# A change to a kernel

A Trainium2 kernel in raw Bass. Each change is traced through the code before it is run; then its result is given, and at the end why.

## The inputs

From the reference program:

~~~python
D_MODEL = 1024
BATCH = 1
SEQ = 2048
DEPTH = 1
GRID_W = 64
CTX_LEN = 256
MIX_W = D_MODEL
HEAD_DIM = 64
GDN_W = MIX_W // 2
HGRN_W = MIX_W - GDN_W
GDN_HEADS = GDN_W // HEAD_DIM
HGRN_HEADS = HGRN_W // HEAD_DIM
CONV_W = 3
CHUNK = 64
D_FF = 4 * D_MODEL
N_MOD = 6
EPS = 1e-6
LB_FLOOR = 1e-30
IN_SIZES = (3 * GDN_W, GDN_W, 4 * GDN_HEADS, HGRN_W, HGRN_W, HGRN_W, HGRN_W, HGRN_W)
N_IN = 4 * GDN_W + 4 * GDN_HEADS + 5 * HGRN_W
kernel_name = 'hybrid_gdn_hgrn2_prefix_dit'
_drawn_inputs = setup_inputs
def setup_inputs(seed: int = 0) -> dict:
    key = jax.random.key(seed)
    ks = jax.random.split(key, 20)
    nrm = lambda k, shape, s: jax.random.normal(k, shape, jnp.float32) * s
    x = nrm(ks[0], (BATCH, SEQ, D_MODEL), 1.0)
    c = nrm(ks[1], (BATCH, D_MODEL), 1.0)
    ctx = nrm(ks[2], (BATCH, CTX_LEN, D_MODEL), 1.0)
    c_ctx = nrm(ks[3], (D_MODEL,), 1.0)
    w_mod = nrm(ks[4], (DEPTH, D_MODEL, N_MOD * D_MODEL), D_MODEL ** -0.5)
    b_mod = nrm(ks[5], (DEPTH, N_MOD * D_MODEL), 0.02)
    norm1_g = 1.0 + nrm(ks[6], (DEPTH, D_MODEL), 0.05)
    norm2_g = 1.0 + nrm(ks[7], (DEPTH, D_MODEL), 0.05)
    w_in = nrm(ks[8], (DEPTH, D_MODEL, N_IN), D_MODEL ** -0.5)
    conv_w = nrm(ks[9], (DEPTH, CONV_W, 3 * GDN_W), CONV_W ** -0.5)
    a_log = jnp.log(jax.random.uniform(ks[10], (DEPTH, 2, GDN_HEADS), jnp.float32, 1.0, 16.0))
    dt_bias = jnp.log(jnp.expm1(jax.random.uniform(ks[11], (DEPTH, 2, GDN_HEADS), jnp.float32, 1e-3, 1e-1)))
    gdn_norm_g = 1.0 + nrm(ks[12], (DEPTH, HEAD_DIM), 0.05)
    hgrn_norm_g = 1.0 + nrm(ks[13], (DEPTH, HEAD_DIM), 0.05)
    lb_logits = nrm(ks[14], (DEPTH, 2, HGRN_W), 0.5)
    w_out = nrm(ks[15], (DEPTH, MIX_W, D_MODEL), MIX_W ** -0.5)
    w_mlp1 = nrm(ks[16], (DEPTH, D_MODEL, D_FF), D_MODEL ** -0.5)
    w_mlp2 = nrm(ks[17], (DEPTH, D_FF, D_MODEL), D_FF ** -0.5)
    final_g = 1.0 + nrm(ks[18], (D_MODEL,), 0.05)
    return {'x': x, 'c': c, 'ctx': ctx, 'c_ctx': c_ctx, 'w_mod': w_mod, 'b_mod': b_mod,
            'norm1_g': norm1_g, 'norm2_g': norm2_g, 'w_in': w_in, 'conv_w': conv_w,
            'a_log': a_log, 'dt_bias': dt_bias, 'gdn_norm_g': gdn_norm_g, 'hgrn_norm_g': hgrn_norm_g,
            'lb_logits': lb_logits, 'w_out': w_out, 'w_mlp1': w_mlp1, 'w_mlp2': w_mlp2, 'final_g': final_g}
def setup_inputs(seed=0):
    import zlib
    import numpy as np
    out = dict(_drawn_inputs(seed))
    spreads = {}
    factors = {'ctx': 6.992, 'c_ctx': 5.646, 'gdn_norm_g': 3.738, 'hgrn_norm_g': 4.815}
    for name, (base, spread) in spreads.items():
        noise = np.random.default_rng([zlib.crc32(name.encode()), seed]).standard_normal(out[name].shape)
        drawn = base * np.exp(spread * noise) if base else spread * noise
        out[name] = __import__('jax').numpy.asarray(drawn.astype(out[name].dtype))
    for name, factor in factors.items():
        out[name] = (out[name] * factor).astype(out[name].dtype)
    return out
~~~

## The kernel

This version passes the check below. Parts that the changes do not touch are left out, as marked.

~~~python
from contextlib import ExitStack
import numpy as np
import concourse.bass as bass
from concourse import mybir
from concourse.alu_op_type import AluOpType as ALU
F32 = mybir.dt.float32
F32R = mybir.dt.float32r
I32 = mybir.dt.int32
ACT = mybir.ActivationFunctionType
AX_X = mybir.AxisListType.X
ds = bass.ds
P = 128
# ... lines 13 to 15 left out
TOK = CTX + SEQ
HD = 64
HEADS = 8
PAIRS = HEADS // 2
GRID_W = 64
ROWS = SEQ // GRID_W
CH = 64
NCH = TOK // CH
# ... lines 24 to 29 left out
TB = 512
# ... lines 31 to 35 left out
K_INCL, K_EYE, K_L1T, K_LV, K_SEL, K_LAST = 3, 4, 5, 6, 16, 18
# ... lines 37 to 71 left out
def prime(eng, *sems):
    for s in sems:
        eng.sem_inc(s, 1)
M_SHIFT1, M_GATE1, M_SHIFT2, M_GATE2, M_XSHIFT = 0, 16, 24, 40, 48
def phase_front(nc, e):
# ... lines 77 to 80 left out
    with nc.cleanup_on_exit(), ExitStack() as ctx:
        def sb(n, s, dt=F32):
            return ctx.enter_context(nc.sbuf_tensor(n, s, dt))
        def sem(n):
            return nc.alloc_semaphore(name="n_" + n)
# ... lines 86 to 365 left out
def phase_project(nc, e):
    with ExitStack() as ctx:
        def sb(n, s, dt=F32):
            return ctx.enter_context(nc.sbuf_tensor(n, s, dt))
        def sem(n):
            return ctx.enter_context(nc.semaphore(n))
# ... lines 372 to 443 left out
        with nc.Block() as block:
            @block.sync
            def _(sp):
# ... lines 447 to 467 left out
                def store(m):
# ... lines 469 to 471 left out
                    for h in range(2):
                        d = e.skqv[t % 2 * HD:(t % 2 + 1) * HD, :, t // 2 * 2 + (1, 0, 2)[k] * PAIRS + h, :]
                        r = y[h * HD:(h + 1) * HD, :].rearrange("p (c t) -> p c t", t=CH)
                        sp.dma_start(d[:, 0:NCH, :], r).then_inc(y_out[m % 2], 16)
                        sp.dma_start(d[:, NCH:NCH + CCH, :], r[:, 0:CCH]).then_inc(y_out[m % 2], 16)
# ... lines 477 to 556 left out
            def _(pool):
# ... lines 558 to 563 left out
                for x in range(MC * KT):
# ... lines 565 to 579 left out
                    if k == KT - 1:
                        pool.sem_inc(m_acc, 1)
# ... lines 582 to 584 left out
            def _(act):
# ... lines 586 to 591 left out
                nc.scalar.activation(whi[:, 0].rearrange("p k (q r) -> p k q r", q=4),
                                     raw[:, 0, :, 0:AB_W].unsqueeze(2).to_broadcast([P, KT, 4, AB_W]), ACT.Copy).then_inc(w_hi, 1)
# ... lines 594 to 604 left out
                act.sem_inc(ab_a, 5)
# ... lines 606 to 639 left out
                for m in range(QKV):
# ... lines 641 to 661 left out
                    if m >= QK:
                        act.wait_ge(act_y, 5 * m + 5)
                        act.sem_inc(y_ready[m % 2], 1)
                def one_kind(kind, col, has, b):
                    bl = blocks_of(has)
                    n = len(bl)
                    with act.Fori(0, TILES // 2) as i:
                        for u in range(2):
# ... lines 670 to 698 left out
                            act.sem_inc(act_y, n)
                            if kind in ("ga", "hv", "gb"):
                                act.sem_inc(y_ready[u], 1)
                walk(one_kind)
            @block.vector
            def _(dve):
# ... lines 705 to 724 left out
                dve.memset(m[:, 0:AL:CH], 0.0).then_inc(ab_d, 1)
# ... lines 726 to 728 left out
                dve.memset(m[:, 0:AL:CH], 1.0).then_inc(ab_d, 1)
                dve.memset(m[:, CH - 1:AL:CH], 0.0).then_inc(ab_d, 1)
# ... lines 731 to 753 left out
                for m in range(QKV):
                    split(m % 2, m + 3)
                    conv(m, 0)
                    if 1 <= m <= QK:
# ... lines 758 to 760 left out
                        dve.sem_inc(y_ready[(m - 1) % 2], 1)
# ... lines 762 to 771 left out
                def one_kind(kind, col, has, b):
                    with dve.Fori(0, TILES // 2) as i:
                        for u in range(2):
# ... lines 775 to 777 left out
                            if kind in ("hff", "hfb"):
# ... lines 779 to 786 left out
                                dve.sem_inc(y_ready[u], 1)
                            if kind == "hq":
# ... lines 789 to 791 left out
                                dve.sem_inc(y_ready[u], 1)
# ... lines 793 to 799 left out
Q_GAM, Q_CN, Q_BETA, Q_KDEC, Q_EG, Q_EGO, Q_REST = range(7)
def at(i, n0, per, c):
    return n0 * per + c if i is None else i * per + (n0 * per + c)
# ... lines 803 to 812 left out
        last = dve.tensor_tensor_scan(sc[HD:P, h, a + 1:b], f[HD:P, h, a:b - 1], one[1], 1.0, ALU.mult, ALU.mult)
# ... lines 814 to 835 left out
def phase_gdn(nc, e):
    with nc.cleanup_on_exit(), ExitStack() as ctx:
        def sb(n, s, dt=F32):
            return ctx.enter_context(nc.sbuf_tensor(n, s, dt))
        def sem(n):
            return nc.alloc_semaphore(name=n)
        W = [2, PAIRS, CH]
        msk = sb("g_msk", [P, K_PAIR + 1 - K_INCL, P])
        rows = sb("g_rows", [72, 8, P])
        colq = sb("g_colq", [P, 7, NCH, 2, PAIRS])
        glq = sb("g_glq", [P, NCH, 2 * PAIRS])
# ... lines 847 to 853 stand in the diff
        kd, z, vn, o1, o, s, s1 = (sb("g_" + n, [P, *W]) for n in ("kd", "z", "vn", "o1", "o", "s", "s1"))
        carry = sb("g_carry", [1, 8])
        pa, pc, pb, pd = (ctx.enter_context(nc.psum_tensor("g_p" + n, [P, 2, *W], F32)) for n in "acbd")
        const_in, rows_in, turned, prep, prep_a = (sem("g_" + n) for n in ("const", "rows_in", "turned", "prep", "prep_a"))
        kqa_in, kvb_in, qb_in, grow_in, o_out, go = (sem("g_" + n) for n in ("kqa_in", "kvb_in", "qb_in", "grow_in", "oout", "go"))
        kkq_done, kv_turned, ks_done, qs_done = sem("g_kkq"), sem("g_kv"), sem("g_ks"), sem("g_qs")
        k_turned = sem("g_kt")
        tz_done, kdvn_done, amvn_done = sem("g_tz"), sem("g_kdvn"), sem("g_amvn")
        tx_done, pa_done, pred_done = sem("g_tx"), sem("g_pa"), sem("g_pred")
        tx_clear = sem("g_txc")
        tx2_done, pa2_done, pred2_done = sem("g_tx2"), sem("g_pa2"), sem("g_pred2")
        tx_ready, tx2_ready, tx_rest = sem("g_txr"), sem("g_txr2"), sem("g_txrest")
        nn_ready, tt_half, tt_init, am_ready, kd_ready = sem("g_nn"), sem("g_tth"), sem("g_tti"), sem("g_am"), sem("g_kd")
# ... lines 867 to 873 stand in the diff
        def wide(k):
            return slot(k).rearrange("p (g t) -> p g t", g=2).unsqueeze(2).to_broadcast([P, *W])
        def heads_first(t):
            return t.rearrange("p g (w y) t -> p y (g w) t", y=2)
# ... lines 878 to 883 left out
        def replace(eng, t, src, l):
            n = edge(l)
            for g in range(2):
                to = t[:, :, 2 * g:2 * g + 2, :].rearrange("p y w t -> p y (w t)")
                new = banks(src)[:, :, (2 * P + n) * g:(2 * P + n) * g + P]
                where = msk[:, K_LV + 2 * l + g - K_INCL:K_LV + 2 * l + g - K_INCL + 1, :].to_broadcast([P, 2, P]).bitcast(I32)
# ... lines 890 to 892 left out
        def col(t):
            return t.unsqueeze(3).to_broadcast([P, *W])
# ... lines 895 to 898 left out
        def steps(eng, first, body):
            first()
            body(None, 0, True, False, True)
            with eng.Fori(0, NCH - 2) as i:
                body(i, 1, True, True, True)
            body(None, NCH - 1, True, True, False)
            body(None, NCH, False, True, False)
        def steps_by_two(eng, first, body):
            first()
            body(None, 0, True, False, True)
            with eng.Fori(0, (NCH - 2) // 2) as i:
                body(i, 1, True, True, True)
                body(i, 2, True, True, True)
            body(None, NCH - 1, True, True, False)
            body(None, NCH, False, True, False)
        def by_two(i, n0, per, c):
            return n0 * per + c if i is None else i * (2 * per) + (n0 * per + c)
        def chunks(i, n):
            if i is None:
                return n, NCH + CCH - 1 - n
            return i + n, i * (-1) + (NCH + CCH - 1 - n)
        with nc.Block() as block:
            @block.sync
            def _(sp):
                prime(sp, o_out)
                def load_rows(i, n):
                    for g in range(2):
                        v = e.sgam[g][ds(chunks(i, n)[g], 1)].rearrange("c (a h) t -> h c a t", h=2)
                        for h in range(2):
                            sp.dma_start(grow[h * HD:(h + 1) * HD, g:g + 1],
                                         v[h].unsqueeze(0).to_broadcast([HD, 1, PAIRS, CH])).then_inc(grow_in, 16)
                def load_kqa(i, n):
                    for g in range(2):
                        src = e.skqv[:, ds(chunks(i, n)[g], 1), 0:2 * PAIRS]
                        sp.dma_start(kqa[:, g].rearrange("p (c j) a t -> p c (j a t)", c=1),
# ... lines 934 to 947 left out
                def first():
# ... lines 949 to 958 left out
                    sp.wait_ge(d_ready, 1)
                    load_rows(None, 1)
                def body(i, n):
                    if i is not None or n < NCH - 2:
                        sp.wait_ge(d_ready, at(i, n, 1, 2))
                        load_rows(i, n + 2)
                    if i is not None or n < NCH:
                        sp.wait_ge(kkq_done, at(i, n, 1, 1))
                        load_kqa(i, n + 1)
                    if i is not None or n > 1:
                        store(i, n - 2)
                    if i is not None or n < NCH:
                        if i is not None or n:
                            sp.wait_ge(ks_done, at(i, n, 1, 0))
                        load_kvb(i, n)
                        if i is not None or n:
                            sp.wait_ge(qs_done, at(i, n, 1, 0))
                        load_qb(i, n)
# ... lines 977 to 988 left out
                sp.wait_ge(o_out, 32 * NCH + 1)
            @block.tensor
            def _(pe):
                def to_tokens(out, l, r, straight=True):
                    for g in range(2):
                        for w in range(2):
                            for b in range(2):
                                for h in range(2):
                                    y = w if straight else w ^ h
                                    last = nc.tensor.matmul(out(halves(h), b, 2 * g + y), l(halves(b), g, 2 * w + h),
                                                            r(halves(b), g, 2 * w + h), start=True, stop=True)
                    return last
# ... lines 1001 to 1046 left out
                def part(t, first, second):
                    def view(r, y, a):
                        at = (first, second)[a // 2] + a % 2 * CH
                        return banks(t)[r, y, at:at + CH]
# ... lines 1051 to 1055 left out
                def side(t, w):
                    return lambda r, g, a: t[r, g, w, a, :]
                def chan(t, j):
                    return lambda r, g, a: t[r, g, j, a, :]
# ... lines 1060 to 1067 left out
                def first():
                    warm(4)
                    pe.wait_ge(rows_in, 16 * 8)
                    for j in range(8):
                        last = nc.tensor.transpose(
                            (pa, pc)[j // 4][:, 0].rearrange("p w a t -> p (w a t)")[:, 72 * (j % 4):72 * (j % 4) + 72],
# ... lines 1074 to 1078 left out
                    tot = pa[:, 1].rearrange("p w a t -> p (w a t)")
                    for d in range(2):
                        nc.tensor.matmul(tot[:, 144 * d:144 * d + 144], slot(K_SEL + d), colq[:, Q_GAM, :, d, :], start=True, stop=True)
                    nc.tensor.matmul(pc[:, 1].rearrange("p w a t -> p (w a t)")[:, 0:288], slot(K_PAIR),
                                     colq[:, Q_BETA], start=True, stop=True)
                    for d in range(2):
                        for h in range(2):
                            n = 2 * d + h
                            for b in range(2):
                                last = nc.tensor.matmul(
                                    pb[halves(b), 0].rearrange("p w a t -> p (w a t)")[:, 72 * n:72 * n + 72],
                                    slot(K_LAST + d)[:, halves(h)], colq[:, Q_GAM, :, d, b::2], start=True, stop=True)
                    last.then_inc(turned, 1)
                    warm(2)
                    pe.wait_ge(prep, 5)
                    pe.wait_ge(prep_a, 1)
                    gram(None, 0)
                    warm(3)
# ... lines 1097 to 1113 stand in the diff
                        turn(turned_at(pa, l), inverse(tt))
                        to_channels(straight(pa, l), tile(nn), inverse(tt)).then_inc(tx_done, 1)
                    def grown(l):
                        pe.wait_ge(tx_ready, at(i, n, 3, l + 1))
                        pe.wait_ge(tx_rest, at(i, n, 3, l + 1))
                        pe.sem_inc(go, 1)
                        to_tokens(straight(pa, l), by_head(turned_at(txs, l)), by_head(straight(txs, l))).then_inc(pa_done, 1)
                    def late_product(l):
                        pe.wait_ge(pred2_done, at(i, m, 3, l - 2))
                        pe.wait_ge(nn2_ready, at(i, m, 1, 1))
                        pe.sem_inc(go, 1)
                        turn(turned_at(pc, l), inverse(tt2))
                        to_channels(straight(pc, l), tile(nn2), inverse(tt2)).then_inc(tx2_done, 1)
                    def late_grown(l):
                        pe.wait_ge(tx2_ready, at(i, m, 2, l - 2))
                        pe.sem_inc(go, 1)
                        to_tokens(straight(pc, l), by_head(turned_at(txs2, l)), by_head(straight(txs2, l))).then_inc(pa2_done, 1)
                    def handed_grown():
                        pe.wait_ge(tx_ready, at(i, n, 3, 3))
# ... lines 1133 to 1138 stand in the diff
                        pe.wait_ge(kvb_in, at(i, n, 32, 32))
                        if c:
                            pe.wait_ge(o1_ready, at(i, m, 1, 1))
                        pe.sem_inc(go, 1)
                        turn(side(pd, 0), chan(kvb, 0), 1).then_inc(k_turned, 1)
                    def turn_values():
                        if c:
                            pe.wait_ge(vn_ready, at(i, m, 1, 1))
                        pe.sem_inc(go, 1)
                        turn(side(pb, 1), chan(kvb, 1)).then_inc(kv_turned, 1)
                    def ks():
                        pe.wait_ge(s_ready, at(i, m, 1, 1))
                        pe.wait_ge(o_ready, at(i, m, 1, 1))
                        pe.sem_inc(go, 1)
                        to_tokens(side(pb, 0), chan(kvb, 0), of_state).then_inc(ks_done, 1)
                    def qs():
                        pe.wait_ge(z_ready, at(i, m, 1, 1))
                        pe.wait_ge(qb_in, at(i, m, 32, 32))
                        pe.sem_inc(go, 1)
                        to_tokens(side(pd, 0), tile(qb), of_state, False).then_inc(qs_done, 1)
                    def tz():
                        pe.wait_ge(pred2_done, at(i, m, 3, 3))
# ... lines 1161 to 1166 stand in the diff
                    def amvn():
                        pe.wait_ge(amb_ready, at(i, m, 1, 1))
                        pe.wait_ge(vn_ready, at(i, m, 1, 1))
                        pe.sem_inc(go, 1)
                        back(side(pb, 0), tile(amb), tile(vn)).then_inc(amvn_done, 1)
# ... lines 1172 to 1195 left out
                    if c:
                        qs()
                        late_grown(4)
                    if a:
# ... lines 1200 to 1215 stand in the diff
                    body(i, 1, True, True, True)
                body(None, NCH, False, True, False)
            @block.scalar
            def _(act):
                at = by_two
                def distances(i, n):
                    act.wait_ge(d_ready, at(i, n, 1, 1))
                    nc.scalar.activation(dd[:, :, :, :], dd[:, :, :, :], ACT.Abs).then_inc(abs_ready, 1)
                def decays(i, n):
                    act.wait_ge(abs_ready, at(i, n, 1, 1))
                    if i is not None or n:
                        act.wait_ge(nn_ready, at(i, n, 1, 0))
                    nc.scalar.activation(ee[:, :, :, :], dd[:, :, :, :], ACT.Exp, scale=-1.0).then_inc(exp_ready, 1)
                def first():
                    act.dma_start(msk[:, :, :], e.consts[:, K_INCL:K_PAIR + 1, :]).then_inc(const_in, 16)
                    for g in range(2):
                        act.dma_start(kqa[:, g].rearrange("p (c j) a t -> p c (j a t)", c=1),
# ... lines 1233 to 1254 left out
                def body(i, n, a, c, pre):
                    m = n - 1
                    def take(l):
                        act.wait_ge(tx_done, at(i, n, 3, l + 1))
                        nc.scalar.activation(needed(txs[:, 0:1], l), needed(pa[:, 0:1], l), ACT.Copy).then_inc(tx_ready, 1)
                    def late_take(l):
                        act.wait_ge(tx2_done, at(i, m, 2, l - 2))
                        nc.scalar.activation(needed(txs2[:, :], l), needed(pc[:, :], l), ACT.Copy).then_inc(tx2_ready, 1)
                    def keep_am():
                        act.wait_ge(am_ready, at(i, n, 1, 1))
                        if c:
                            act.wait_ge(amvn_done, at(i, n, 1, 0))
                        src = am[n % 2]
                        nc.scalar.activation(amb[:, :, 0:2, :], src[:, :, 0:2, :], ACT.Copy)
                        nc.scalar.activation(amb[halves(1), :, 2:4, :], src[halves(0), :, 2:4, :], ACT.Copy)
                        nc.scalar.activation(amb[halves(0), :, 2:4, :], src[halves(1), :, 2:4, :], ACT.Copy).then_inc(amb_ready, 1)
                    def hand_nn():
                        act.wait_ge(nn_ready, at(i, n, 1, 1))
                        if c:
                            act.wait_ge(tx2_done, at(i, m, 2, 2))
                        nc.scalar.activation(nn2[:, :, :, :], nn[:, :, :, :], ACT.Copy).then_inc(nn2_ready, 1)
                    def hand_tt():
                        act.wait_ge(pred_done, at(i, n, 2, 2))
                        if c:
                            act.wait_ge(tz_done, at(i, m, 1, 1))
                        nc.scalar.activation(tt2[:, :, :, :], tt[:, :, :, :], ACT.Copy).then_inc(tt2_ready, 1)
                    if a:
                        take(0)
                    if c:
                        late_take(3)
                    if pre:
                        distances(i, n + 1)
                        decays(i, n + 1)
                    if a:
                        take(1)
                    if c:
                        late_take(4)
                    if a:
                        hand_nn()
                        take(2)
                    if a:
                        hand_tt()
                        keep_am()
                steps_by_two(act, first, body)
            @block.gpsimd
            def _(pool):
                def gaps(i, n):
                    nc.gpsimd.tensor_copy(cola[:, :, :, :].unsqueeze(2), colq[:, 0:3, ds(i + n if i is not None else n, 1)])\
                        .then_inc(cola_ready, 1)
                    pool.wait_ge(cola_ready, at(i, n, 1, 1))
                    pool.wait_ge(grow_in, at(i, n, 64, 64))
# ... lines 1306 to 1318 stand in the diff
                def take_colb(i, n):
                    st = i + n if i is not None else n
                    nc.gpsimd.tensor_copy(colb[:, :, :, :].unsqueeze(2), colq[:, Q_KDEC:Q_REST, ds(st, 1)])
                    nc.gpsimd.tensor_copy(glb[:, :, :].rearrange("p g (o s) -> p o (g s)", o=1),
                                          glq[:, ds(st, 1)]).then_inc(colb_ready, 1)
                def first():
                    nc.gpsimd.memset(s[:, :, :, :], 0.0).then_inc(s_ready, 1)
                    nc.gpsimd.memset(txs[:, :, :, :, :], 0.0)
                    nc.gpsimd.memset(txs2[:, :, :, :, :], 0.0).then_inc(tx_clear, 1)
                    pool.wait_ge(prep, 5)
                    pool.wait_ge(const_in, 16)
# ... lines 1330 to 1346 stand in the diff
                        pool.wait_ge(colb_ready, at(i, m, 1, 1))
# ... lines 1348 to 1353 stand in the diff
                            pool.wait_ge(s1_ready, at(i, m, 1, 1))
                        take_colb(i, n)
                steps(pool, first, body)
            @block.vector
# ... lines 1358 to 1378 stand in the diff
                    for y, k in ((pa, Q_GAM), (pc, Q_BETA)):
                        v = y[:, 0].rearrange("p w a t -> p (w a t)")
                        for d in range(2):
# ... lines 1382 to 1387 left out
                    tot = pa[:, 1].rearrange("p w a t -> p (w a t)")
                    for d in range(2):
                        near = tot[:, 144 * d:144 * d + 144].rearrange("p (c a) -> p c a", a=PAIRS)
# ... lines 1391 to 1398 stand in the diff
                    context_scans(dve, e, 0, 5)
                def body(i, n, a, c, pre):
                    m = n - 1
                    def take_rest(i, n, l):
                        dve.wait_ge(tx_done, at(i, n, 3, l + 1))
                        dve.tensor_copy(needed(txs[:, 1:2], l), needed(pa[:, 1:2], l)).then_inc(tx_rest, 1)
                    def grow_block(l):
                        dve.wait_ge(pa_done, at(i, n, 2, l + 1))
                        dve.memset(carry[:, l:l + 1], 0.0)
                        replace(dve, tt, pa, l).then_inc(pred_done, 1)
                    def late_block(l):
                        dve.wait_ge(pa2_done, at(i, m, 3, l - 1))
                        dve.memset(carry[:, l:l + 1], 0.0)
                        replace(dve, tt2, pc, l).then_inc(pred2_done, 1)
                    def solved():
                        dve.wait_ge(tz_done, at(i, m, 1, 1))
                        dve.tensor_copy(vn[:, :, :, :], pb[:, :, 1]).then_inc(vn_ready, 1)
                    def handed_block():
                        dve.wait_ge(pa2_done, at(i, n, 3, 1))
                        dve.wait_ge(tt2_ready, at(i, n, 1, 1))
                        dve.memset(carry[:, 2:3], 0.0)
                        replace(dve, tt2, pc, 2).then_inc(pred2_done, 1)
                    def keys():
# ... lines 1422 to 1425 left out
                        dve.tensor_tensor(heads_first(kd), pd[:, :, 0], heads_first(col(colb[:, Q_KDEC - 3])), ALU.mult).then_inc(kd_ready, 1)
                    def residual():
                        dve.wait_ge(colb_ready, at(i, m, 1, 1))
                        dve.wait_ge(ks_done, at(i, m, 1, 1))
                        dve.tensor_tensor(heads_first(z), pb[:, :, 0], heads_first(col(colb[:, Q_EG - 3])), ALU.mult).then_inc(z_half, 1)
                    def residual_end():
                        dve.wait_ge(z_half, at(i, m, 1, 1))
                        dve.wait_ge(kv_turned, at(i, m, 1, 1))
                        dve.tensor_tensor(heads_first(z), heads_first(z), pb[:, :, 1], ALU.subtract).then_inc(z_ready, 1)
                    def carried():
                        dve.wait_ge(qs_done, at(i, m, 1, 1))
                        dve.tensor_tensor(heads_first(o1), pd[:, :, 0], heads_first(col(colb[:, Q_EGO - 3])), ALU.mult).then_inc(o1_ready, 1)
                    def state():
                        dve.wait_ge(kdvn_done, at(i, m, 1, 1))
                        dve.wait_ge(s1_ready, at(i, m, 1, 1))
                        dve.tensor_tensor(s[:, :, :, :], s1[:, :, :, :], pd[:, :, 1], ALU.add).then_inc(s_ready, 1)
# ... lines 1442 to 1450 left out
                    if i is None and n == NCH:
# ... lines 1452 to 1456 left out
                    if c:
                        late_block(3)
# ... lines 1459 to 1463 left out
                    if i is None and n == NCH:
                        context_scans(dve, e, 14, 16)
                    if a:
                        grow_block(1)
# ... lines 1468 to 1475 stand in the diff
                        solved()
# ... lines 1477 to 1488 stand in the diff
                    if a:
                        keys()
                steps_by_two(dve, first, body)
def phase_hgrn_context(nc, e):
    with ExitStack() as ctx:
        def sb(n, s, dt=F32):
            return ctx.enter_context(nc.sbuf_tensor(n, s, dt))
        def sem(n):
            return ctx.enter_context(nc.semaphore(n))
# ... lines 1498 to 1502 left out
        with nc.Block() as block:
            @block.vector
            def _(dve):
                dve.wait_ge(turned, 2)
                dve.tensor_copy(kt[:, 8:16, :].rearrange("p (b a) t -> p b (a t)", b=2), ps[:, 2:4, :]).then_inc(copied, 1)
                for j in range(4):
                    dve.wait_ge(summed, j + 1)
                    for lo, slot in ((0, j // 2), (HD, 1 - j // 2)):
                        last = dve.tensor_copy(e.delta[lo:lo + HD, slot, HB * (j % 2):HB * (j % 2) + HB, :].rearrange("p h d -> p (h d)"),
# ... lines 1512 to 1542 left out
def phase_hgrn_chunks(nc, e):
    with nc.cleanup_on_exit(), ExitStack() as ctx:
        def sb(n, s, dt=F32):
            return ctx.enter_context(nc.sbuf_tensor(n, s, dt))
        def sem(n):
            return nc.alloc_semaphore(name=n)
# ... lines 1549 to 1554 left out
        W = [HEADS, C2]
# ... lines 1556 to 1560 left out
        am, ax = (turns(n, [P, HEADS, HD]) for n in ("am", "ax"))
# ... lines 1562 to 1564 left out
        pf, pb = (ctx.enter_context(nc.psum_tensor(f"b_p{n}", [P, 2, HEADS, HD], F32)) for n in "fb")
        px = ctx.enter_context(nc.psum_tensor("b_px", [P, 2, HEADS, HD], F32))
        py = ctx.enter_context(nc.psum_tensor("b_py", [P, PAIRS, C2], F32))
        const_in, go, load_go, warm = sem("b_const"), sem("b_go"), sem("b_load_go"), sem("b_warm")
        f_in, k_in, q_in, v_in = ([[e.b_in[n][g], sem(f"b_{n}_in{g}1")] for g in range(2)] for n in "fkqv")
        v_turned, vt_ready, seed, a_seed = sems("v_turned"), sems("vt"), sems("seed"), sems("a_seed")
# ... lines 1571 to 1577 left out
        def at(i, j, per, c):
            return j * per + c if i is None else i * (2 * per) + (j * per + c)
# ... lines 1580 to 1615 left out
        with nc.Block() as block:
            @block.sync
            def _(sp):
# ... lines 1619 to 1631 left out
                def q_free(g, i, m):
                    if again(i, m):
                        sp.wait_ge(seed[g], at(i, m, 1, -1))
                        sp.sem_inc(load_go, 1)
                        sp.wait_ge(q_up[g], at(i, m, L2, 1 - 2 * L2))
                        sp.sem_inc(load_go, 1)
                def f_free(g, i, m):
                    if again(i, m):
                        sp.wait_ge(q_up[g], at(i, m, L2, 1 - 2 * L2))
                        sp.sem_inc(load_go, 1)
                        sp.wait_ge(k_up[g], at(i, m, L2, 1 - 2 * L2))
                        sp.sem_inc(load_go, 1)
                        sp.wait_ge(g_first[g], at(i, m, 1, -1))
                        sp.sem_inc(load_go, 1)
# ... lines 1646 to 1657 left out
                def v_rows(g, i, m):
                    if again(i, m):
                        sp.wait_ge(v_turned[g], at(i, m, 1, -1))
                        sp.sem_inc(load_go, 1)
                    sp.dma_start(vb[g][m % 2][:, :, :],
                                 e.shv[:, :, ds(place(g, i, m)[1], C2)].rearrange("a p t -> p a t")).then_inc(v_in[g][m % 2], 16)
                def k_free(g, i, m):
                    if again(i, m):
                        sp.wait_ge(kt_full[g], at(i, m, 1, -1))
                        sp.sem_inc(load_go, 1)
                        sp.wait_ge(km_up[g], at(i, m, L2, -L2))
                        sp.sem_inc(load_go, 1)
# ... lines 1670 to 1675 left out
                def past(g, i, j, l):
                    sp.wait_ge(level_done[g], at(i, j, L2, l + 1))
                    sp.sem_inc(load_go, 1)
# ... lines 1679 to 1746 left out
            def _(pe):
                lo, hi = slice(0, HD), slice(HD, P)
                def head(g, i, m):
# ... lines 1750 to 1758 left out
                    pe.sem_inc(go, 1)
# ... lines 1760 to 1762 left out
                    last.then_inc(seed[g], 1)
                def level(g, i, m, l):
# ... lines 1765 to 1775 left out
                    pe.sem_inc(go, 1)
# ... lines 1777 to 1782 left out
                def across(g, i, m):
# ... lines 1784 to 1788 left out
                    pe.sem_inc(go, 1)
# ... lines 1790 to 1793 left out
                def tail(g, i, m):
# ... lines 1795 to 1798 left out
                    pe.sem_inc(go, 1)
# ... lines 1800 to 1803 left out
                def sums(g, i, m):
# ... lines 1805 to 1808 left out
                    pe.sem_inc(go, 1)
# ... lines 1810 to 1819 left out
                    values(am[g][p], False).then_inc(o_half[g], 1)
                    pe.wait_ge(o_half[g], at(i, m, 1, 1))
                    pe.wait_ge(a_last[g], at(i, m, 1, 1))
                    pe.sem_inc(go, 1)
                    values(ax[g][p], True).then_inc(o_full[g], 1)
                    tail_space(pe, g, i, m, vt_ready, d_taken)
                    pe.sem_inc(go, 1)
# ... lines 1827 to 1833 left out
                def warm_up():
# ... lines 1835 to 1839 left out
                    pe.sem_inc(go, 1)
# ... lines 1841 to 1844 left out
                def body(i, j, a, c, pre):
                    for l in range(L2):
                        if a:
                            for g in range(2):
                                if l < NA:
                                    level(g, i, j, l)
                                else:
                                    across(g, i, j)
                        if c and l in (0, 2):
                            tail(l // 2, i, j - 1)
                        if c and l in (1, 3):
                            sums(l // 2, i, j - 1)
                        if pre and l in (4, 5):
                            head(l - 4, i, j + 1)
# ... lines 1859 to 1862 left out
            def _(act):
# ... lines 1864 to 1868 left out
                def head(g, i, m):
# ... lines 1870 to 1872 left out
                    act.wait_ge(seed[g], at(i, m, 1, 1))
                    nc.scalar.activation(am[g][p][:, :, :], px[:, 0, :, :], ACT.Copy).then_inc(a_seed[g], 1)
# ... lines 1875 to 1906 left out
                def body(i, j, a, c, pre):
                    for l in range(L2):
                        if a:
                            for g in range(2):
                                level(g, i, j, l)
                        if c and l in (0, 2):
                            tail(l // 2, i, j - 1)
                        if c and l in (1, 3):
                            outputs(l // 2, i, j - 1)
                        if pre and l in (3, 4):
                            keys(l - 3, i, j + 1)
                        if pre and l in (4, 5):
                            head(l - 4, i, j + 1)
# ... lines 1920 to 1964 left out
                def body(i, j, a, c, pre):
                    if not a:
                        return
                    for l in range(L2):
                        for g in range(2):
                            level(g, i, j, l)
                        if l + 2 <= L2:
                            for g in range(2):
                                products(g, i, j, l + 2)
                        if pre and l in (4, 5):
                            head(l - 4, i, j + 1)
                    for g in range(2):
                        total(g, i, j)
                steps(pool, first, body)
            @block.vector
            def _(dve):
                def attend(g, i, m, l):
                    p = m % 2
                    dve.wait_ge(level_done[g], at(i, m, L2, l + 1))
                    if l == 0:
                        dve.wait_ge(a_seed[g], at(i, m, 1, 1))
                    else:
                        dve.wait_ge(a_up[g], at(i, m, NA, l))
                    for which, y in ((1, pf[:, g]), (0, pb[:, g])):
                        where = msk[:, l, :].bitcast(I32).rearrange("p (b w s) -> p b w s", w=2, s=1 << l)[:, :, which, :]
                        n = HD >> l + 1
                        x = 4 * l + 2 * g + which
                        dve.memset(carry[:, x:x + 1], 0.0)
                        last = dve.copy_predicated(half(am[g][p][:, :, :], l, which),
                                                   where.unsqueeze(1).to_broadcast([P, HEADS, n, 1 << l]),
                                                   half(y, l, which))
                    last.then_inc(a_up[g], 1)
# ... lines 1997 to 2034 left out
                def body(i, j, a, c, pre):
                    for l in range(L2):
                        if a:
                            for g in range(2):
                                level(g, i, j, l)
                        if c and l in (1, 3):
                            tail(l // 2, i, j - 1)
                        if pre and l in (4, 5):
                            head(l - 4, i, j + 1)
                steps(dve, first, body)
def phase_hgrn_states(nc, e):
    NS = NC2 + NL2
    with ExitStack() as ctx:
        def sb(n, s, dt=F32):
            return ctx.enter_context(nc.sbuf_tensor("s_" + n, s, dt))
        def sem(n):
            return ctx.enter_context(nc.semaphore("s_" + n))
# ... lines 2052 to 2060 left out
        G, at = TB // CH, nc.sbuf_base
# ... lines 2062 to 2292 left out
def phase_merge(nc, e):
    G = TB // CH
    with ExitStack() as ctx:
        def sb(n, s, dt=F32):
            return ctx.enter_context(nc.sbuf_tensor(n, s, dt))
        def sem(n):
            return ctx.enter_context(nc.semaphore(n))
# ... lines 2300 to 2319 left out
        with nc.Block() as block:
# ... lines 2321 to 2366 left out
            def _(act):
# ... lines 2368 to 2388 left out
                act.dma_start(e.o_gate[:, :].rearrange("p (k d) -> p k d", k=KT),
                              e.sgate[0:KT, :].unsqueeze(0).to_broadcast([P, KT, P])).then_inc(gate_in, 16)
# ... lines 2391 to 2473 left out
def phase_out(nc, e):
    FC = FF // D
    with ExitStack() as ctx:
        def sb(n, s, dt=F32):
            return ctx.enter_context(nc.sbuf_tensor("o_" + n, s, dt))
        def sem(n):
            return ctx.enter_context(nc.semaphore("o_" + n))
# ... lines 2481 to 2486 left out
        pre = sb("pre", [P, 7, TB])
# ... lines 2488 to 2555 left out
        with nc.Block() as block:
            @block.sync
            def _(sp):
# ... lines 2559 to 2621 left out
                def h_store(i):
                    sp.wait_ge(h_joined, 4 * (i + 1))
                    sp.dma_start(e.sh[i // UPB][:, :, :, i % UPB * P:(i % UPB + 1) * P],
                                 pre[:, :, :].rearrange("p q (k j) -> p q k j", j=P)).then_inc(h_out, 16)
                def pre_load(t):
# ... lines 2627 to 2631 left out
                    for n in range(2):
                        sp.dma_start(pre[:, 0::2, :].rearrange("p (n h) c -> p n h c", n=2)[:, n], src[:, n]).then_inc(pre_in, 16)
                def pre_store(t):
                    sp.wait_ge(pre_joined, 4 * (t + 1))
                    sp.dma_start(e.sw2[t // 4][:, :, t % 4, :], pre[:, :, :]).then_inc(pre_out, 16)
                x_load(0)
                x_load(1)
                sp.dma_start(gate[:, :].rearrange("p (k d) -> p k d", k=KT),
                             e.sgate[3 * KT:4 * KT, :].unsqueeze(0).to_broadcast([P, KT, P])).then_inc(g2_in, 16)
                for i in range(N + 2):
                    last, first = i in LAST_OF, i - 1 in LAST_OF
                    for q in range(7):
# ... lines 2644 to 2670 left out
                        if q == 5 and i == M2 + 3:
                            sp.wait_ge(pre_gated, 64)
                            sp.dma_start(gate[:, :], e.final_g.unsqueeze(0).to_broadcast([P, D])).then_inc(gf_in, 16)
# ... lines 2674 to 2995 left out
def program(nc, a):
# ... lines 2997 to 3002 left out
    with ExitStack() as ctx:
        def dram(n, s):
            return nc.dram_tensor("scr_" + n, s, F32, kind="Internal").ap()
        def sb(n, s, dt=F32):
            return ctx.enter_context(nc.sbuf_tensor(n, s, dt))
# ... lines 3008 to 3054 left out
~~~

## The check

Each version is built for the chip and then run in the instruction-level simulator with its race detector on. The run must end, and the outputs must be finite and agree with the reference within bounds. A version can fail by a data race, a semaphore race, a deadlock, NaN or inf, wrong values, a read of memory that it has not written, or a refusal by the build. The simulator fills memory that was never written with NaN and refuses most reads of bytes that still belong to an earlier tile.

## Change 1, to the kernel above

~~~diff
--- before.py
+++ after.py
@@ -847,7 +847,8 @@
         kqa, kvb, qb = sb("g_kqa", [P, 2, 2, PAIRS, CH]), sb("g_kvb", [P, 2, 2, PAIRS, CH]), sb("g_qb", [P, *W])
         grow = sb("g_grow", [P, *W])
         cola, colb, glb = sb("g_cola", [P, 3, 2, PAIRS]), sb("g_colb", [P, 3, 2, PAIRS]), sb("g_glb", [P, 2, PAIRS])
-        dd, ee, ei, c1, c1e, c2 = (sb("g_" + n, [P, *W]) for n in ("dd", "ee", "ei", "c1", "c1e", "c2"))
+        dd, ee, ei = (sb("g_" + n, [P, *W]) for n in ("dd", "ee", "ei"))
+        c1, c1e, seed = (sb("g_" + n, [P, 2, PAIRS, CH // 2]) for n in ("c1", "c1e", "seed"))
         nn, nn2, tt, tt2, amb = (sb("g_" + n, [P, *W]) for n in ("nn", "nn2", "tt", "tt2", "amb"))
         am = [sb(f"g_am{p}", [P, *W]) for p in range(2)]
         txs, txs2 = sb("g_txs", [P, 2, *W]), sb("g_txs2", [P, 2, *W])
@@ -867,7 +868,8 @@
         nn2_ready, tt2_ready, amb_ready = sem("g_nn2"), sem("g_tt2"), sem("g_amb")
         z_half, z_ready, o1_ready, o_ready, s_ready = sem("g_zh"), sem("g_z"), sem("g_o1"), sem("g_o"), sem("g_s")
         vn_ready, exp_ready, s1_ready = sem("g_vn"), sem("g_exp"), sem("g_s1")
-        cola_ready, d_ready, abs_ready, c_half, c_ready = sem("g_cola"), sem("g_d"), sem("g_abs"), sem("g_ch"), sem("g_c")
+        cola_ready, d_ready, abs_ready, c_half = sem("g_cola"), sem("g_d"), sem("g_abs"), sem("g_ch")
+        kq_done, tt_pre = sem("g_kq"), sem("g_ttp")
         c1e_ready, ei_ready, colb_ready = sem("g_c1e"), sem("g_ei"), sem("g_colb")
         def slot(k):
             return msk[:, k - K_INCL, :]
@@ -1097,17 +1099,19 @@
                 def gram(i, n):
                     pe.wait_ge(kqa_in, at(i, n, 32, 32))
                     if i is not None or n:
+                        pe.wait_ge(am_ready, at(i, n, 1, 0))
+                    pe.sem_inc(go, 1)
+                    to_tokens(side(pc, 0), chan(kqa, 0), chan(kqa, 1)).then_inc(kq_done, 1)
+                    if i is not None or n:
                         pe.wait_ge(tx_ready, at(i, n, 3, 0))
                         pe.wait_ge(tx_rest, at(i, n, 3, 0))
                     pe.sem_inc(go, 1)
-                    to_tokens(side(pa, 0), chan(kqa, 0), chan(kqa, 0))
-                    to_tokens(side(pa, 1), chan(kqa, 0), chan(kqa, 1)).then_inc(kkq_done, 1)
+                    to_tokens(side(pa, 0), chan(kqa, 0), chan(kqa, 0)).then_inc(kkq_done, 1)
                 def body(i, n, a, c, pre):
                     m = n - 1
                     def product(l):
                         if l == 0:
                             pe.wait_ge(tt_init, at(i, n, 1, 1))
-                            pe.wait_ge(am_ready, at(i, n, 1, 1))
                         else:
                             pe.wait_ge(pred_done, at(i, n, 2, l))
                         pe.sem_inc(go, 1)
@@ -1133,6 +1137,8 @@
                         pe.wait_ge(tx_rest, at(i, n, 3, 3))
                         if c:
                             pe.wait_ge(pred2_done, at(i, m, 3, 3))
+                        if pre:
+                            pe.wait_ge(am_ready, at(i, n, 1, 2))
                         pe.sem_inc(go, 1)
                         to_tokens(straight(pc, 2), by_head(turned_at(txs, 2)), by_head(straight(txs, 2))).then_inc(pa2_done, 1)
                     def turn_keys():
@@ -1161,6 +1167,7 @@
                         pe.sem_inc(go, 1)
                         across(side(pb, 1), inverse(tt2), tile(z)).then_inc(tz_done, 1)
                     def kdvn():
+                        pe.wait_ge(vn_ready, at(i, m, 1, 1))
                         pe.wait_ge(o1_ready, at(i, m, 1, 1))
                         pe.sem_inc(go, 1)
                         keyed(side(pd, 1), tile(kd), tile(vn)).then_inc(kdvn_done, 1)
@@ -1200,16 +1207,18 @@
                         product(2)
                     if c:
                         tz()
-                    if a:
-                        turn_keys()
                     if pre:
                         gram(i, n + 1)
                     if a:
-                        handed_grown()
+                        turn_keys()
+                    if c:
+                        kdvn()
+                    if a:
                         turn_values()
                     if c:
                         amvn()
-                        kdvn()
+                    if a:
+                        handed_grown()
                 first()
                 body(None, 0, True, False, True)
                 with pe.Fori(0, NCH - 1) as i:
@@ -1306,13 +1315,27 @@
                     if i is not None or n:
                         pool.wait_ge(exp_ready, at(i, n, 1, 0))
                     nc.gpsimd.tensor_tensor(dd[:, :, :, :], grow[:, :, :, :], col(cola[:, Q_GAM]), ALU.subtract).then_inc(d_ready, 1)
+                def odd(t, g):
+                    return t[:, g, :, 1 - g::2]
                 def seeds(i, n):
-                    nc.gpsimd.tensor_tensor(c2[:, :, :, :], wide(K_EYE), col(cola[:, Q_BETA]), ALU.mult).then_inc(c_ready, 1)
-                    nc.gpsimd.tensor_tensor(c1[:, :, :, :], wide(K_L1T), col(cola[:, Q_CN]), ALU.mult).then_inc(c_half, 1)
+                    for g in range(2):
+                        own = slot(K_L1T)[:, g * CH + 1 - g:(g + 1) * CH:2].unsqueeze(1).to_broadcast([P, PAIRS, CH // 2])
+                        last = nc.gpsimd.tensor_tensor(c1[:, g], own, cola[:, Q_CN, g].unsqueeze(2).to_broadcast([P, PAIRS, CH // 2]),
+                                                       ALU.mult)
+                    last.then_inc(c_half, 1)
+                def diagonals(i, n):
+                    if i is not None or n:
+                        pool.wait_ge(tx_done, at(i, n, 3, 0))
+                        pool.wait_ge(tt2_ready, at(i, n, 1, 0))
+                    eye = slot(K_EYE)[:, 0:CH].unsqueeze(1).unsqueeze(1).to_broadcast([P, 2, PAIRS, CH])
+                    beta = cola[:, Q_BETA].rearrange("p g (w y) -> p y (g w)", y=2).unsqueeze(3).to_broadcast([P, 2, PAIRS, CH])
+                    nc.gpsimd.tensor_tensor(tt[:, :, :, :], eye, beta, ALU.mult).then_inc(tt_pre, 1)
                 def masked(i, n):
                     pool.wait_ge(c_half, at(i, n, 1, 1))
                     pool.wait_ge(exp_ready, at(i, n, 1, 1))
-                    nc.gpsimd.tensor_tensor(c1e[:, :, :, :], c1[:, :, :, :], ee[:, :, :, :], ALU.mult).then_inc(c1e_ready, 1)
+                    for g in range(2):
+                        last = nc.gpsimd.tensor_tensor(c1e[:, g], c1[:, g], odd(ee, g), ALU.mult)
+                    last.then_inc(c1e_ready, 1)
                     if i is not None or n:
                         pool.wait_ge(am_ready, at(i, n, 1, 0))
                     nc.gpsimd.tensor_tensor(ei[:, :, :, :], ee[:, :, :, :], wide(K_INCL), ALU.mult).then_inc(ei_ready, 1)
@@ -1330,17 +1353,12 @@
                     gaps(None, 0)
                     seeds(None, 0)
                     masked(None, 0)
+                    diagonals(None, 0)
                     pool.wait_ge(prep_a, 2)
                 def body(i, n, a, c, pre):
                     m = n - 1
                     if pre:
                         gaps(i, n + 1)
-                    if a:
-                        pool.wait_ge(tt_half, at(i, n, 1, 1))
-                        pool.wait_ge(c_ready, at(i, n, 1, 1))
-                        nc.gpsimd.tensor_tensor(tt[:, :, :, :], tt[:, :, :, :], heads_first(c2), ALU.add).then_inc(tt_init, 1)
-                    if pre:
-                        pool.wait_ge(tt_init, at(i, n, 1, 1))
                         seeds(i, n + 1)
                     if c:
                         pool.wait_ge(s_ready, at(i, m, 1, 1))
@@ -1348,6 +1366,7 @@
                         nc.gpsimd.tensor_tensor(s1[:, :, :, :], s[:, :, :, :], col(glb[:, :, :]), ALU.mult).then_inc(s1_ready, 1)
                     if pre:
                         masked(i, n + 1)
+                        diagonals(i, n + 1)
                     if a:
                         if c:
                             pool.wait_ge(o1_ready, at(i, m, 1, 1))
@@ -1358,21 +1377,31 @@
             def _(dve):
                 prime(dve, o_ready)
                 at = by_two
+                def odd_heads(t, g):
+                    return t[:, :, 2 * g:2 * g + 2, 1 - g::2]
+                def own_heads(t, g):
+                    return t[:, g].rearrange("p (w y) t -> p y w t", y=2)
                 def decay(i, n):
-                    dve.wait_ge(exp_ready, at(i, n, 1, 1))
                     dve.wait_ge(kkq_done, at(i, n, 1, 1))
                     dve.wait_ge(c1e_ready, at(i, n, 1, 1))
-                    if i is not None or n:
-                        dve.wait_ge(tt2_ready, at(i, n, 1, 0))
-                    dve.tensor_tensor(tt[:, :, :, :], pa[:, :, 0], heads_first(c1e), ALU.mult).then_inc(tt_half, 1)
+                    for g in range(2):
+                        last = dve.tensor_tensor(own_heads(seed, g), odd_heads(pa[:, :, 0], g), own_heads(c1e, g), ALU.mult)
+                    last.then_inc(tt_half, 1)
+                    dve.wait_ge(exp_ready, at(i, n, 1, 1))
                     if i is not None or n:
                         dve.wait_ge(nn2_ready, at(i, n, 1, 0))
                     dve.tensor_tensor(heads_first(nn), pa[:, :, 0], heads_first(ee), ALU.mult).then_inc(nn_ready, 1)
+                    dve.wait_ge(tt_half, at(i, n, 1, 1))
+                    dve.wait_ge(tt_pre, at(i, n, 1, 1))
+                    for g in range(2):
+                        last = dve.tensor_tensor(odd_heads(tt, g), odd_heads(tt, g), own_heads(seed, g), ALU.add)
+                    last.then_inc(tt_init, 1)
                 def attend(i, n):
                     dve.wait_ge(ei_ready, at(i, n, 1, 1))
+                    dve.wait_ge(kq_done, at(i, n, 1, 1))
                     if i is not None or n > 1:
                         dve.wait_ge(amb_ready, at(i, n, 1, -1))
-                    dve.tensor_tensor(heads_first(am[n % 2]), pa[:, :, 1], heads_first(ei), ALU.mult).then_inc(am_ready, 1)
+                    dve.tensor_tensor(heads_first(am[n % 2]), pc[:, :, 0], heads_first(ei), ALU.mult).then_inc(am_ready, 1)
                 def first():
                     dve.wait_ge(tx_clear, 1)
                     dve.wait_ge(turned, 1)
@@ -1391,8 +1420,8 @@
                         dve.tensor_tensor(colq[:, Q_REST, :, d, :], near, colq[:, Q_GAM, :, d, :], ALU.subtract)
                     mate = pc[:, 1].rearrange("p w a t -> p (w a t)")[:, 0:288].rearrange("p (c d a) -> p c d a", d=2, a=PAIRS)
                     dve.tensor_tensor(colq[:, Q_CN], colq[:, Q_BETA], mate, ALU.mult).then_inc(prep, 1)
+                    attend(None, 0)
                     decay(None, 0)
-                    attend(None, 0)
                     dve.memset(e.c_s[:, :, :], 1.0).then_inc(e.c_ones, 1)
                     dve.wait_ge(e.c_ones, 1)
                     dve.wait_ge(e.c_in["f"], 16)
@@ -1468,8 +1497,8 @@
                     if i is None and n == 0:
                         context_scans(dve, e, 9, 12)
                     if c:
+                        late_block(4)
                         carried()
-                        late_block(4)
                     if a:
                         take_rest(i, n, 2)
                     if c:
@@ -1477,12 +1506,13 @@
                     if i is None and n == NCH:
                         context_decays(dve, e)
                     if pre:
+                        attend(i, n + 1)
                         decay(i, n + 1)
-                        attend(i, n + 1)
+                    if c:
+                        state()
                     if a:
                         handed_block()
                     if c:
-                        state()
                         output()
                     if pre:
                         take_rest(i, n + 1, 0)
~~~

### Trace

1. Hunks in order.
   - Buffers: `c2` goes; `c1`, `c1e` and the new `seed` are [128, 2, 4, 32].
   - Semaphores: `c_ready` goes; `kq_done` and `tt_pre` come.
   - `gram`: the k·q product moves from `side(pa, 1)` to `side(pc, 0)`, waits `am_ready` at(i,n,1,0) and raises `kq_done`. k·k stays in `pa` and raises `kkq_done`. `product(0)` loses its `am_ready` wait.
   - `handed_grown`: under `if pre`, it gains `pe.wait_ge(am_ready, at(i, n, 1, 2))`.
   - `kdvn`: gains a `vn_ready` wait.
   - PE order becomes product(2), tz, gram, turn_keys, kdvn, turn_values, amvn, handed_grown.
   - Pool: half-width `seeds` and `masked`; `diagonals` writes `tt`; the old add into `tt` goes, with its `tt_half`, `c_ready` and `tt_init` waits.
   - DVE: `decay` builds `seed`, `nn`, then adds into `tt` and raises `tt_init`. `attend` reads `pc[:, :, 0]` and runs before `decay`. `late_block(4)` precedes `carried`; `state` precedes `handed_block`.

2. Shapes. `odd_heads(tt, g)` is [128, 2, 2, 32], as is `own_heads(seed, g)`. In `diagonals`, output, eye and beta are all [128, 2, 4, 64]. Every pool operand is SBUF. Each DVE op on PSUM takes one PSUM input, within the limit the Trainium skill's PSUM page gives. These operands are legal.

3. Does the k·q write into `pc` hit live data? `pc[:, g]` is 512 fp32, one bank per g, so side 0 shares banks with the late blocks. Earlier users of `pc` are late_product and late_grown, read by late_take and `late_block(4)`. On PE, `tz` comes just before gram and waits `pred2_done` at 3m+3, so `late_block(4)` has finished. The next writer, `handed_grown`, must follow attend(n+1), hence its new wait. The order is right, provided the count can be reached.

4. Does `product(0)` overwrite `pa` under a reader? `attend` no longer reads `pa`. The `nn` op does, and DVE, a strict FIFO, issues it before the add that raises `tt_init`. `product(0)` waits `tt_init` n+1.

5. Is `tt` free when `diagonals(n+1)` writes it? It waits `tx_done` 3(n+1) and `tt2_ready` n+1: the third product of chunk n has read it and `hand_tt` has copied it. For trip i the pool call is diagonals(i, 2), giving 3i+6 and i+2 with n = i+1. The counts match.

6. Is `c1e` free for masked(n+1)? It waits `exp_ready` n+2; ACT `decays(n+1)` waits `nn_ready` n+1, which follows the seed read of decay(n). That line replaces the removed `tt_half` wait.

7. `cola`: diagonals(n) reads it and gaps(n+1) rewrites it with no pool wait on `tt_pre` in the printed lines. Both are pool instructions on the same partitions, and each Q7 core finishes its share of one before starting the next. A hazard is not shown here.

8. Middle trip, n = 5, m = 4. tz ends, then gram(6) waits `am_ready` 6 (attend 0..5 done). DVE solved, then attend(6) on `kq_done` 7 and `ei_ready` 7. Pool masked(6) needs `exp_ready` 7 and `am_ready` 6, both reachable. decay(6) needs `kkq_done` 7 and `tt_pre` 7; `tt2_ready` 6 follows `tz_done` 5 and `pred_done` 12. kdvn needs `vn_ready` 5, already raised by solved. handed_grown needs `am_ready` 7, raised by attend(6). No cycle in a middle trip.

9. Last trips, where the engines' loops differ. TOK = 256 + 2048 = 2304, so NCH = 36. DVE uses `steps_by_two`: body(0) has pre, the loop covers n = 1..34 with pre, and `body(None, NCH - 1, True, True, False)` has no pre. Calls of attend: one in `first()` and one each for n = 0..34, so 36 in all. Only `attend` carries `.then_inc(am_ready, 1)` in the printed lines, so `am_ready` ends at 36.

10. PE does not use `steps`. It runs `with pe.Fori(0, NCH - 1) as i:` with `body(i, 1, True, True, True)`, so i = 0..34 and n = 1..35, all with pre True. Thus at n = 35 PE still issues gram(36), an extra product. Can that gram pass? SP body 35 loads kqa(36), since `n < NCH` holds, so `kqa_in` reaches 32·37; its `am_ready` wait is 36, which attend(35) reaches; `tx_ready` 108 and `tx_rest` 108 are reached too. The extra gram was harmless because nobody needed its result.

11. In that same trip, handed_grown runs its `if pre` wait: at(34, 1, 1, 2) = 34 + 1 + 2 = 37. `am_ready` stops at 36. Could another increment supply the 37th? A prime is ruled out by `keep_am`, which waits `am_ready` n+1 to mean attend(n) is done, and `prime(dve, o_ready)` names only `o_ready`. DVE at n = 35 goes from `state` to `handed_block`, which waits `pa2_done` 3·35+1 = 106, raised only by that stuck handed_grown. PE and DVE both stop.

12. Remaining: `kdvn` before `turn_values` leaves `pd` and `pb` order intact, as `keys` follows `state` on DVE and `turn_values` waits `vn_ready`.

13. Ranking: the wait for `am_ready` 37 on PE's final loop trip is unreachable on every schedule. No earlier race was found, with step 7 the only loose point. The forecast is a hang in the GDN phase at chunk 35.

Verdict before the run: it deadlocks (chance of passing: 4 in 100).

### Result

The version failed with a data race.

~~~text
RaceCondition: Single-core race (core 0)
WRITE(g_cola) without proper synchronization with prior op READ(g_cola) which is Pool instruction #216, but this WRITE is only synchronized with Pool instructions through #212.
Prior Instruction I-8236 :  PL TensorTensor out=[dt.float32@g_tt_set:[[512, 128], [1, 512]]] in=[dt.float32@g_msk_set+128:[[2304, 128], [0, 2], [0, 4], [1, 64]], dt.float32@g_cola_set+16:[[24, 128], [1, 2], [2, 4], [0, 64]]] op=AluOpType.mult  update:S[g_ttp]++1
Current Instruction I-8238 :  PL TensorCopy wait:S[g_prep_a]>=2 out=[dt.float32@g_cola_set:[[24, 128], [1, 24]]] in=[dt.float32@g_colq_set+8:[[2016, 128], [288, 3], [1, 8]]]  update:S[g_cola]++1
~~~

## Trying a fix

The message names diagonals' read of `cola` (#216, raising `g_ttp`) and the copy into `g_cola` that opens `gaps`, ordered only after Pool #212. The change removed the pool's waits on `tt_half`, `c_ready` and `tt_init` and put `diagonals` last, with nothing waiting for it. Step 7 dismissed this pair by issue order. Chunk n needs n earlier diagonals: `tt_pre` at(i, n, 1, 0), placed before the copy, which also guards the `c1` that `seeds` rewrites. A second fault is step 11's: PE at n = 35 asks `am_ready` for 37, while `attend` runs 36 times. No attend(36) reads `pc`, so that wait has no job there. Peeling the trip lets Python omit it, and keeping `pre` True retains gram(36) with its `kqa_in` wait for the last load.

~~~diff
--- before.py
+++ after.py
@@ -1138,5 +1138,5 @@
                         if c:
                             pe.wait_ge(pred2_done, at(i, m, 3, 3))
-                        if pre:
+                        if i is not None or n < NCH - 1:
                             pe.wait_ge(am_ready, at(i, n, 1, 2))
                         pe.sem_inc(go, 1)
@@ -1222,6 +1222,7 @@
                 first()
                 body(None, 0, True, False, True)
-                with pe.Fori(0, NCH - 1) as i:
+                with pe.Fori(0, NCH - 2) as i:
                     body(i, 1, True, True, True)
+                body(None, NCH - 1, True, True, True)
                 body(None, NCH, False, True, False)
             @block.scalar
@@ -1309,4 +1310,6 @@
             def _(pool):
                 def gaps(i, n):
+                    if i is not None or n:
+                        pool.wait_ge(tt_pre, at(i, n, 1, 0))
                     nc.gpsimd.tensor_copy(cola[:, :, :, :].unsqueeze(2), colq[:, 0:3, ds(i + n if i is not None else n, 1)])\
                         .then_inc(cola_ready, 1)
~~~

In pool trip i, gaps(i, 2) waits for i + 2, raised by diagonals 0 to i + 1, all issued earlier, so the wait closes the race and cannot block. PE's loop now covers n = 1 to 34 and asks for at most 36; the peeled n = 35 asks nothing. gram(36) still passes on counts 36 and 108. The risk is a further race between the moved `pc`, `pd` or `tt` accesses, or something in left-out PE lines. Chance of passing: 76 in 100.

The patched version passed the check.

The pass confirms that both mends together let the check finish; the patched version was not run on a chip. The hang never ran by itself, so the PE hunks are not proven alone. The cause says "with nothing waiting for it", but `dve.wait_ge(tt_pre, at(i, n, 1, 1))` does wait; only Pool had no wait. Within `body`, `take_colb` follows `diagonals`. None of the three removed Pool waits covered the `seeds` reads of `cola` before the next `gaps`; a wait that did is the one on `c_half` in `masked`, which is still there but now comes before the beta read.

## Why change 1 failed

The rule that decides the race is the check's: before a Pool rewrite, Pool must wait on an increment ordered after the Pool read of the same bytes, or execute an explicit drain after that read, whatever the program order.

Before the change both `seeds` products, the last readers of `cola`, were covered: `masked` waited `c_half`, raised by the later one, before the next `gaps`. The diff moved the beta read behind `masked`, past that wait.

The second rule is that a wait's count must be one that the code reaches. The `am_ready` wait in `handed_grown` is new; the old PE loop could run its last trip with `pre` True because no wait there counted an `attend` beyond the last.

For the chip, the Trainium skill's GPSIMD page says a core starts instruction N+1 once its share of N is finished. Both operands start at partition 0 and span 128, so the same core reads and then rewrites each partition. On that text only the checker objects to the `cola` pair, and the patch's `tt_pre` wait only quiets the check, while its PE hunks remove a wait that could never be met; this was not run on a chip.

The trace in hindsight. Step 7 found the exact pair and the missing `tt_pre` wait, then closed it with "A hazard is not shown here". It applied the chip's per-core order where the check's race detector decides. The old code showed the stricter rule: Pool's own add read `c2` and raised `tt_init`, and `pool.wait_ge(tt_init, at(i, n, 1, 1))` stood before `seeds` rewrote `c2`. Step 1 listed the removed waits and step 6 matched `tt_half` to `c1e`, but the trace never asked which wait had covered the reads of `cola`. `c1` stayed covered: before `seeds` rewrites it, `gaps` waits `cola_ready`, raised by a Pool copy that follows the `c1e` products.

Steps 10 and 11 recount correctly. Their hang was not run, since the race comes at the first `gaps` after `first()`, and the patched version removes both faults at once. Step 13 ranked the hang first and called step 7 only a loose point.

To carry over. When a Pool read of a buffer is moved behind the last semaphore wait that covered it, check that Pool itself waits on that reader's increment, or on one ordered after it, or drains explicitly, before Pool rewrites the buffer; this race detector does not accept Pool program order.
